# A change to a kernel

A Trainium2 kernel in raw Bass. Each change is traced through the code before it is run; then its result is given, and at the end why.

## The inputs

From the reference program:

~~~python
D_MODEL = 1024
BATCH = 1
SEQ = 256
DEPTH = 1
GLA_HEADS = 4
GLA_DK = D_MODEL // 16
GLA_DV = D_MODEL // 8
GLA_LOWRANK = 16
GLA_TAU = 16.0
GLA_CHUNK = 64
MOBA_HEADS = 4
MOBA_DH = 128
MOBA_BLOCK = 256
MOBA_TOPK = 3
MOBA_QCHUNK = 32
NUM_BUCKETS = 32
MAX_DISTANCE = 128
MAX_EXACT = NUM_BUCKETS // 2
D_FF = 2816
FFN_RES = 0.5
EPS = 1e-6
N_MOD = 9
GLA_QK_W = GLA_HEADS * GLA_DK
GLA_V_W = GLA_HEADS * GLA_DV
MOBA_W = MOBA_HEADS * MOBA_DH
IN_SIZES = (GLA_QK_W, GLA_QK_W, GLA_V_W, GLA_LOWRANK, GLA_V_W, MOBA_W, MOBA_W, MOBA_W, D_MODEL, D_MODEL)
IN_WIDTH = sum(IN_SIZES)
DEPTH_2 = 2
HEAD_DIM = 64
CONV_CH = 256
CONV_WIDTH = 3
HGRN_HEADS = 4
HGRN_DK = 64
HGRN_DV = 64
HGRN_QK = HGRN_HEADS * HGRN_DK
HGRN_WIDTH = HGRN_HEADS * HGRN_DV
CHUNK = 64
FOX_HEADS = 8
FOX_WIDTH = FOX_HEADS * HEAD_DIM
Q_BLOCK = 128
MIX_WIDTH = CONV_CH + HGRN_WIDTH + FOX_WIDTH
MIX_IN = sum(MIX_IN_SIZES)
MASK_VALUE = -1e30
_drawn_inputs = setup_inputs
def setup_inputs(seed=0):
    out = dict(first_inputs(seed))
    for name, value in second_inputs(seed + 1).items():
        if name != "x":
            out[name + "_2"] = value
    return out
def setup_inputs(seed=0):
    import zlib
    import numpy as np
    out = dict(_drawn_inputs(seed))
    spreads = {}
    factors = {'b_ada': 4.005,
     'norm_ff1': 4.383,
     'norm_mix': 2.799,
     'b_gla_lr': 5.848,
     'gla_norm': 6.442,
     'norm_ff2': 4.536,
     'ffn1_norm_2': 3.597,
     'hgrn_out_gain_2': 8.0,
     'fox_q_gain_2': 8.0,
     'fox_k_gain_2': 8.0,
     'ffn2_norm_2': 5.39}
    for name, (base, spread) in spreads.items():
        noise = np.random.default_rng([zlib.crc32(name.encode()), seed]).standard_normal(out[name].shape)
        drawn = base * np.exp(spread * noise) if base else spread * noise
        out[name] = __import__('jax').numpy.asarray(drawn.astype(out[name].dtype))
    for name, factor in factors.items():
        out[name] = (out[name] * factor).astype(out[name].dtype)
    return out
~~~

## The kernel

This version passes the check below. Parts that the changes do not touch are left out, as marked.

~~~python
from contextlib import ExitStack
import concourse.bass as bass
from concourse import mybir
import numpy as np
F32 = mybir.dt.float32
F32R = mybir.dt.float32r
U8 = mybir.dt.uint8
ALU = mybir.AluOpType
ACT = mybir.ActivationFunctionType
AX_X = mybir.AxisListType.X
P = 128
T = 256
TT = T // P
D = 1024
# ... lines 15 to 24 left out
PIECE = D
# ... lines 26 to 31 left out
TAU = 16.0
GLA_CHUNKS = [("lq", 0, "f"), ("lk", 256, "f"), ("lv0", 512, "t"), ("lv1", 768, "t"),
              ("aq0", 1552, "f"), ("aq1", 1808, "f"), ("ak0", 2064, "f"), ("ak1", 2320, "f"),
              ("av0", 2576, "t"), ("av1", 2832, "t"), ("g0", 1040, "f"), ("g2", 1296, "f")] + \
             [(f"g{4 + 2 * i}", 3088 + 256 * i, "f") for i in range(8)]
MIX_CHUNKS = [("g8", 1024, "f"), ("lq", 768, "f"), ("aq0", 1792, "f"), ("aq1", 2048, "f"),
              ("ak0", 2304, "f"), ("ak1", 2560, "f"), ("av0", 2816, "t"), ("g4", 0, "f"), ("av1", 3072, "t"),
              ("g6", 512, "f"), ("g12", 256, "f"), ("lv0", 1280, "t"), ("g0", 1536, "f")]
GLR_AT, GLR_N = 1024, 16
FF_AT, FF_N = 3328, 8
IN_CHUNKS = [GLA_CHUNKS, MIX_CHUNKS, MIX_CHUNKS]
ATT_HEADS = [4, 8, 8]
ATT_DH = [128, 64, 64]
# ... lines 45 to 50 stand in the diff
    def add(name, counts):
        first[name] = len(cols)
        cols.extend(counts)
    def ffn(i):
        add(f"up{i}", [SLOT] * KF)
        add(f"down{i}", [KF // 2 * P] * (2 * KD))
    ffn(0)
    add("in0", [SLOT] * len(GLA_CHUNKS))
    add("branch", [KD * P] * KD)
    add("out0", [SLOT] * 4)
    ffn(1)
    for layer in (1, 2):
        ffn(2 * layer)
        add(f"in{layer}", [SLOT] * len(MIX_CHUNKS))
        add(f"out{layer}", [SLOT] * 4)
# ... lines 66 to 92 left out
C_IDENT, C_ANTI, C_HEAD, C_CAUSAL = 0, 128, 256, 384
C_N = 512
def shape_constants():
    c = np.zeros((P, C_N), np.float32)
    i = np.arange(P)
    c[:, C_IDENT:C_IDENT + P] = np.eye(P)
# ... lines 99 to 118 left out
def build(nc, a, out):
    with ExitStack() as ctx:
        ctx.enter_context(nc.allow_non_contiguous_dma(reason="two vectors of a few elements"))
        def sb(name, shape, dt=F32):
            return ctx.enter_context(nc.sbuf_tensor(name, shape, dt))
        def sem(name):
            return ctx.enter_context(nc.semaphore(name))
        raw = sb("raw", [P, RING, SLOT])
        early = ExitStack()
        ada_first = early.enter_context(nc.sbuf_tensor("ada_first", [P, 2 * RING, SLOT], F32))
        early.close()
# ... lines 130 to 144 left out
        place_of_in_turn = ExitStack()
        mix_lo = place_of_in_turn.enter_context(nc.sbuf_tensor("mix_lo", [P, KD, T], F32R))
        place_of_in_turn.close()
        in_turn = sb("in_turn", [P, 2 * PIECE])
        ada_raw = in_turn[:].rearrange("p (a c) -> p a c", a=2)
        qz = in_turn[:].rearrange("p (a t) -> p a t", t=T)
        const = sb("const", [P, C_N])
        ones = sb("ones", [P, P])
        vec_a = sb("vec_a", [P, P])
        vec_b = sb("vec_b", [P, P])
        c_act = sb("c_act", [P, KD])
        mod = sb("mod", [P, ADA])
        gain = sb("gain", [P, 3, KD])
        half = sb("half", [P, 2 * KD])
        eps = sb("eps", [P, 1])
# ... lines 160 to 168 stand in the diff
        gain_f = sb("gain_f", [P, KD])
        wlr = sb("wlr", [P, KD, GLR_N])
        wlr_gain = sb("wlr_gain", [P, KD, GLR_N])
        ws = sb("ws", [P, 2, 2])
        wff = sb("wff", [P, 2, KD, FF_N])
# ... lines 174 to 180 stand in the diff
        lbt = sb("lbt", [P, 12])
        st_max = sb("st_max", [P, 2, 8])
        scratch = nc.dram_tensor("bias_by_distance", [4, 384], F32)
        intra = sb("intra", [P, 8, P])
        level_mask = sb("level_mask", [P, len(LEVELS) - 1, P], U8)
        toe = sb("toe", [P, 4, T])
        toe_row = toe[0:4, 0:2].rearrange("p a t -> p (a t)")[:, 0:384]
        sumsq_f, sq_f = toe[:, 0:2], toe[:, 2:4]
        rstd_f = toe[:, 1]
        qk_sq = toe
        second = ExitStack()
        ada_second = second.enter_context(nc.sbuf_tensor("ada_second", [P, KD, 2, D // 2], F32))
        second.close()
        def ada_half(half_, k):
            if half_:
                return ada_second[:, k]
            at = (2, 3, RING + 2, RING + 3)[k // 2]
            return ada_first[:, at, k % 2 * D:(k % 2 + 1) * D].rearrange("p (a c) -> p a c", a=2)
        hidden = ExitStack()
        hhi = hidden.enter_context(nc.sbuf_tensor("hhi", [P, KF, T], F32R))
        hlo = hidden.enter_context(nc.sbuf_tensor("hlo", [P, KF, T], F32R))
        hidden.close()
        lv = sb("lv", [P, TT, 512])
        place_of_aq_ak = ExitStack()
        mix_hi = place_of_aq_ak.enter_context(nc.sbuf_tensor("mix_hi", [P, KD, T], F32R))
        place_of_aq_ak.close()
        aq = sb("aq", [P, 4, T])
        ak = sb("ak", [P, 4, T])
        av = sb("av", [P, TT, 512])
        gat = sb("gat", [P, 20, T])
        lq, lk = gat[:, 16:18], gat[:, 18:20]
        mask_in = gat[:, 16:20].rearrange("p a t -> p (a t)")
        early_sum = [toe[:].rearrange("p (a b) t -> p a (b t)", a=2), intra[:].rearrange("p (a b) c -> p a (b c)", a=2)]
        piece_sums = [intra[:].rearrange("p a c -> p (a c)")] * 5 + [gat[:, 12:16].rearrange("p a t -> p (a t)")] * 2
# ... lines 215 to 217 left out
        cross = sb("cross", [P, 4, P])
        prob = sb("prob", [P, 384])
        prob_t = sb("prob_t", [P, 384])
        f_gate, f_log1p = [cross[0:8, 2 * i:2 * i + 2].rearrange("p a c -> p (a c)") for i in range(2)]
        negc = prob_t[0:8, 0:T]
        accs = ctx.enter_context(nc.psum_tensor("accs", [P, 1024], F32))
        psum = [ctx.enter_context(nc.psum_tensor(f"bank{i}", [P, 512], F32)) for i in range(2)]
        wide = ctx.enter_context(nc.psum_tensor("wide", [P, 1024], F32))
        ps_score = ctx.enter_context(nc.psum_tensor("ps_score", [P, 512], F32))
        ps_turn = ctx.enter_context(nc.psum_tensor("ps_turn", [P, 512], F32))
        acc = [accs[:, 0:512], accs[:, 512:1024]]
        ps_stat, ps_mod = psum
        def bank_pair(t):
            return (accs, wide)[t % 2][:].rearrange("p (a c) -> p a c", a=2)
        merged_hi = [hhi[:, (0, 2, 12, 14)[kk]:(0, 2, 12, 14)[kk] + 2] for kk in range(4)]
        merged_lo = [(hhi, hlo)[kk // 2][:, 16 + 2 * (kk % 2):18 + 2 * (kk % 2)] for kk in range(4)]
        ident = const[:, C_IDENT:C_IDENT + P]
# ... lines 235 to 242 stand in the diff
        chunk_used = sem("chunk_used")
        evacuated = sem("evacuated")
        silu_ready = sem("silu_ready")
        hid_ready = sem("hid_ready")
        hhi_ready = sem("hhi_ready")
        hlo_ready = sem("hlo_ready")
        ada_landed = [sem(f"ada_landed{i}") for i in range(2)]
        early_landed = [sem(f"early_landed{i}") for i in range(2 * KD)]
        early_mod = sem("early_mod")
        early_step = sem("early_step")
        masks_in, later, intra_clear = sem("masks_in"), sem("later"), sem("intra_clear")
        wff_ready = sem("wff_ready")
# ... lines 255 to 282 left out
        conv_ready, qz_clear = sem("conv_ready"), sem("qz_clear")
        lin_mixed = sem("lin_mixed")
        stat_f, rms_f, mean_f = sem("stat_f"), sem("rms_f"), sem("mean_f")
        normed = sem("normed")
        lk_ready = sem("lk_ready")
        l_ready = sem("l_ready")
        kexp_in, kexp_out = sem("kexp_in"), sem("kexp_out")
        diffs, decays = sem("diffs"), sem("decays")
        xqk_ready, level_ready, level_taken = sem("xqk_ready"), sem("level_ready"), sem("level_taken")
        lin_ready, lin_taken = sem("lin_ready"), sem("lin_taken")
        lin_sq, lin_stat, lin_rms = sem("lin_sq"), sem("lin_stat"), sem("lin_rms")
        gate_sig = sem("gate_sig")
        f_ready, f_taken, f_log, negc_ready = sem("f_ready"), sem("f_taken"), sem("f_log"), sem("negc_ready")
        scores_ready, max_ready, exp_ready = sem("scores_ready"), sem("max_ready"), sem("exp_ready")
        prob_ready, prob_turned, prob_t_ready = sem("prob_ready"), sem("prob_turned"), sem("prob_t_ready")
# ... lines 298 to 303 stand in the diff
        A_C, A_FF1, A_MIX, A_FF2, A_FIN, A_ADA = 0, 8, 16, 24, 32, 40
        A_GLAN, A_BGL, A_HG, A_FQ, A_FK = 112, 113, 115, 117, 119
        B_FF1, B_MIX, B_FF2, B_LB, B_CONV = 0, 16, 32, 48, 52
        A_ROWS, B_ROWS = 121, 64
        def rows(ap):
            return ap.rearrange("l (k c) -> (l k) c", c=P)
        small_loads = [
            (stage[A_C:A_C + 8, 0], rows(a["c"])), (stage[A_FF1:A_FF1 + 8, 0], rows(a["norm_ff1"])),
            (stage[A_MIX:A_MIX + 8, 0], rows(a["norm_mix"])), (stage[A_FF2:A_FF2 + 8, 0], rows(a["norm_ff2"])),
            (stage[A_FIN:A_FIN + 8, 0], a["norm_final"].rearrange("(k c) -> k c", c=P)),
            (stage[A_ADA:A_ADA + ADA, 0], rows(a["b_ada"])),
            (stage[A_GLAN:A_GLAN + 1, 0], a["gla_norm"]), (stage[A_BGL:A_BGL + 2, 0], rows(a["b_gla_lr"])),
        ]
        for at, name in ((A_HG, "hgrn_out_gain_2"), (A_FQ, "fox_q_gain_2"), (A_FK, "fox_k_gain_2")):
            small_loads += [(stage[at:at + 2, 0, 64 * i:64 * i + 64], a[name]) for i in range(2)]
# ... lines 319 to 342 left out
        def norm_gain(name):
# ... lines 344 to 346 left out
            at = {"up2": B_FF1, "in1": B_MIX, "up3": B_FF2, "up4": B_FF1 + 8, "in2": B_MIX + 8, "up5": B_FF2 + 8}[name]
            return vec_b[:, at:at + 8], zero8
# ... lines 349 to 394 left out
        block = ctx.enter_context(nc.Block())
        @block.sync
        def _(sp):
            def load(n, parts, it=0):
                sp.wait_ge(lo_ready, it * RING + n + 1)
                for dst, src in parts:
                    sp.dma_start(dst, src).then_inc(landed[n % RING], 16)
# ... lines 402 to 413 left out
            def ffn(i):
                n0 = FIRST[f"up{i}"]
                if i == 0:
                    load(n0 + 3, up_parts(i, n0 + 3, 3))
                with sp.Fori(1 if i == 0 else 0, KF // RING) as it:
                    for t in range(RING):
                        load(n0 + t, up_parts(i, n0 + t, t, it), it)
                for t in range(KF // RING * RING, KF):
                    load(n0 + t, up_parts(i, n0 + t, t))
                n0 = FIRST[f"down{i}"]
                with sp.Fori(0, 2 * KD // RING) as it:
                    for t in range(RING):
                        load(n0 + t, down_parts(i, n0 + t, t, it), it)
            def plain(w, n, at):
# ... lines 428 to 437 stand in the diff
                        v = kview(raw, (n0 + t) % RING, KD, P)
                        load(n0 + t, [(v[:, 4 * j:4 * j + 4],
                                       w[0, :, t * P:(t + 1) * P].rearrange("(k p) c -> p k c", p=P))
                                      for j, w in enumerate((a["w_br_gla"], a["w_br_moba"]))])
                n0 = FIRST[f"out{m}"]
                for t in range(4):
                    load(n0 + t, plain(out_w[m], n0 + t, 256 * t))
            for dst, src in small_loads[len(small_loads) // 2:]:
                sp.dma_start(dst, src).then_inc(small, 16)
            for half_ in range(2):
                for k in range(KD):
                    src = a["w_ada"][0, k * P:(k + 1) * P, 0:2 * D].rearrange("p (a c) -> p a c", a=2)
                    sp.dma_start(ada_half(half_, k), src[:, :, half_ * D // 2:(half_ + 1) * D // 2]
# ... lines 451 to 453 left out
            for dst, src in later_loads:
                sp.dma_start(dst, src).then_inc(later, 16)
# ... lines 456 to 463 left out
            for part, ks in enumerate(OUT_PARTS):
                c = slice(ks[0] * P, (ks[-1] + 1) * P)
                sp.wait_ge(out_taken, part + 1)
                sp.dma_start(out[0, :, c].rearrange("(a p) d -> p a d", p=P), staged[:, :, c]).then_inc(stored, 16)
            sp.wait_ge(stored, 16 * len(OUT_PARTS))
        @block.gpsimd
        def _(pool):
            link = Chain(pool, pool_done)
            def ada_load(j, it=0):
                if j >= 2:
                    pool.wait_ge(ada_step, it * RING + j - 1)
                k, at = j % KD, (2 + j // KD) * D
                src = a["w_ada"][0, k * P:(k + 1) * P, at:at + D] if isinstance(it, int) else \
                    a["w_ada"][0, k * P:(k + 1) * P, bass.ds(it * (RING * D // KD) + at, D)]
# ... lines 478 to 481 left out
            def level_diffs(m, l):
# ... lines 483 to 489 left out
                if s == P:
                    nc.gpsimd.tensor_copy(dr, br)
                    last = bl[:, :, s - 1:s].to_broadcast([P, 2, s])
                    ins = nc.gpsimd.tensor_tensor(dl, last, bl, ALU.subtract)
                else:
                    last = bl[:, :, s - 1:s].to_broadcast([P, 2 * T // (2 * s), s])
                    nc.gpsimd.tensor_tensor(dr, br, last, ALU.subtract)
                    ins = nc.gpsimd.tensor_tensor(dl, last, bl, ALU.subtract)
# ... lines 498 to 509 left out
            def conv(m):
                x_, c_, b_, y, tmp = gat[:, 4:6], gat[:, 6:8], gat[:, 12:14], u[:, 0:2], gat[:, 10:12]
                pool.wait_ge(evacuated, 2 + UNIT[f"in{m}"] + [name for name, _, _ in MIX_CHUNKS].index("g12") + 1)
                link(nc.gpsimd.tensor_tensor(x_, x_, c_, ALU.mult))
                def tap(w, hp):
                    at = B_CONV + 6 * (m - 1) + 2 * w + hp
                    return vec_b[:, at:at + 1]
                for hp in range(2):
                    link(nc.gpsimd.tensor_scalar(y[:, hp], x_[:, hp], tap(2, hp), 1.0, ALU.mult, ALU.mult))
                for w, back in ((1, 1), (0, 2)):
                    for hp in range(2):
                        link(nc.gpsimd.tensor_scalar(tmp[:, hp], x_[:, hp], tap(w, hp), 1.0, ALU.mult, ALU.mult))
                    link(nc.gpsimd.tensor_tensor(y[:, :, back:T], y[:, :, back:T], tmp[:, :, 0:T - back], ALU.add))
                nc.gpsimd.tensor_tensor(y, y, b_, ALU.mult).then_inc(conv_ready, 1)
# ... lines 524 to 530 stand in the diff
                        nc.gpsimd.memset(intra[:], 0.0).then_inc(intra_clear, 1)
                    l = s - LIN_FIRST[m]
                    if 1 <= l < len(LEVELS):
                        level_scale(m, l - 1)
                    if 0 <= l < len(LEVELS) - 1:
                        level_diffs(m, l)
                    if m == 0 and 1 <= s < 2 * KD - 1:
                        ada_load(5 * KD + 1 + s)
                if m:
                    conv(m)
            pool.dma_start(const[:], a["shape_constants"]).then_inc(consts, 16)
            pool.wait_ge(early_step, KD + 4)
            ada_load(0)
# ... lines 544 to 557 left out
        def _(act):
# ... lines 559 to 585 left out
            def square(name, m):
# ... lines 587 to 590 left out
                if name == "final":
                    nc.scalar.activation(sq_f[:, m % 2], h[:, m], ACT.Square,
                                         scale=vec_a[:, A_FIN + m:A_FIN + m + 1]).then_inc(squared_f, 1)
# ... lines 594 to 685 left out
            def mixer(m):
                n0, e0 = seg(f"in{m}")
                steps = STEPS[m]
                z, t_, l_ = gat[:, 8:10], gat[:, 4:6], gat[:, 6:8]
# ... lines 690 to 693 left out
                for s in range(steps):
# ... lines 695 to 698 left out
                    if s == (LIN_FIRST[m] - 1 if m else 1):
# ... lines 700 to 705 left out
                        if m:
                            link(nc.scalar.activation(gat[:, 12:14], z, ACT.Exp, scale=-1.0))
                            act.wait_ge(f_taken, m)
                            link(nc.scalar.activation(negc, f_gate, ACT.Abs))
                            link(nc.scalar.activation(negc, negc, ACT.Exp, scale=-1.0))
                        nc.scalar.activation(l_, t_, ACT.Ln, bias=1.0).then_inc(l_ready, 1)
                        if m:
                            for hp in range(2):
                                j = 2 * (m - 1) + hp
                                ins = nc.scalar.activation(gat[:, 14 + hp], gat[:, 12 + hp], ACT.Ln, bias=1.0,
                                                           scale=lb[:, j:j + 1])
                            ins.then_inc(l_ready, 1)
                            nc.scalar.activation(f_log1p, negc, ACT.Ln, bias=1.0).then_inc(f_log, 1)
# ... lines 719 to 721 left out
                    if m and s in (Q_AT + 1, K_AT + 1):
                        c = 2 * (m - 1) + (s == K_AT + 1)
                        for half_, ps in enumerate((ps_turn, ps_score)):
                            act.wait_ge(qk_summed, 2 * c + half_ + 1)
                            link(nc.scalar.activation(qk_sq[:, 2 * half_:2 * half_ + 2],
                                                      ps[:].rearrange("p (a t) -> p a t", a=2), ACT.Ln, bias=eps[:],
                                                      scale=1.0 / ATT_DH[m]))
                        nc.scalar.activation(qk_sq[:], qk_sq[:], ACT.Exp, scale=-0.5).then_inc(qk_root, 1)
# ... lines 730 to 753 left out
                    if m == 0 and s == LIN_OUT[m] + 2:
                        nc.scalar.activation(ds, gat[:, 0:w], ACT.Silu).then_inc(gate_sig, 1)
# ... lines 756 to 758 left out
                if m == 0:
                    act.wait_ge(evacuated, 2 + e0 + steps)
                    nc.scalar.activation(gat[:, 4:20], gat[:, 4:20], ACT.Sigmoid).then_inc(gate_sig, 1)
                else:
                    act.wait_ge(evacuated, 2 + e0 + steps)
                    nc.scalar.activation(ds, gat[:, 0:w], ACT.Silu).then_inc(gate_sig, 1)
# ... lines 765 to 786 left out
            nc.scalar.activation(c_act[:], vec_a[:, A_C:A_C + 8], ACT.Silu).then_inc(c_ready, 1)
            for k in range(KD):
                act.wait_ge(x_turned, k + 1)
                at = wide[:, k % 2 * 512:k % 2 * 512 + T]
                nc.scalar.copy(h[:, k], at)
                nc.scalar.activation(x_sq[k], at, ACT.Square).then_inc(x_taken, 1)
# ... lines 793 to 817 left out
        def _(dve):
            link = Chain(dve, dve_done)
            def split_lo(n, it=0):
                cols = COLS[n]
                dve.wait_ge(hi_ready, it * RING + n + 1)
                nc.vector.tensor_tensor(wlo[:, n % RING, 0:cols], raw[:, n % RING, 0:cols],
                                        whi[:, n % RING, 0:cols].bitcast(F32), ALU.subtract).then_inc(lo_ready, 1)
            def split_lo_half(n, side):
# ... lines 826 to 829 left out
                ins = nc.vector.tensor_tensor(wlo[:, n % RING, c], raw[:, n % RING, c], whi[:, n % RING, c].bitcast(F32),
                                              ALU.subtract)
# ... lines 832 to 836 left out
            def split_merged(kk):
                dve.wait_ge(uhi_ready, KD * SPLITS.index("out0") + 2 * kk + 2)
                nc.vector.tensor_tensor(merged_lo[kk], u[:, 2 * kk:2 * kk + 2], merged_hi[kk].bitcast(F32), ALU.subtract
                                        ).then_inc(ulo_ready, 2)
            def split_shift(name):
                shift = norm_gain(name)[1].unsqueeze(2)
                link(nc.vector.tensor_copy(uhi_shift[:, :, T:T + 1], shift))
                nc.vector.tensor_tensor(uhi_shift[:, :, T + 1:T + 2], shift, uhi_shift[:, :, T:T + 1].bitcast(F32),
                                        ALU.subtract).then_inc(shift_parts, 1)
            def gained_lo(q, g, k, it=0, per=0):
                dve.wait_ge(uhi_ready, it * per + KD * q + k + 1)
                nc.vector.scalar_tensor_tensor(out=tiles_of(ulo, k, it, per), in0=tiles_of(h, k, it, per),
                                               scalar=column(g, k, it, per),
                                               in1=tiles_of(uhi, k, it, per).bitcast(F32),
                                               op0=ALU.mult, op1=ALU.subtract).then_inc(ulo_ready, 1)
# ... lines 852 to 854 left out
            def norm(name, tiles=range(KD)):
                g, b = norm_gain(name)
                q = SPLITS.index("in0u" if name == "in0" else name)
                def low_part(k):
                    dve.wait_ge(uhi_ready, KD * q + k + 1)
                    nc.vector.scalar_tensor_tensor(out=ulo[:, k], in0=u[:, k], scalar=b[:, k:k + 1],
                                                   in1=uhi[:, k].bitcast(F32), op0=ALU.add, op1=ALU.subtract
# ... lines 862 to 875 left out
            def add_pair(name, count, p, it=0, signal=True):
# ... lines 877 to 880 left out
                ins = nc.vector.tensor_tensor(sums, sums, sq_pair, ALU.add)
                if name == "final":
                    dve.wait_ge(squared_f, it * 2 + count)
                    ins = nc.vector.tensor_tensor(sumsq_f, sumsq_f, sq_f, ALU.add)
# ... lines 885 to 888 left out
            def fold():
                return nc.vector.tensor_tensor(sumsq[:], sums[:, 0], sums[:, 1], ALU.add)
            def sums_done(name):
                if name == "final":
                    link(nc.vector.tensor_tensor(sumsq_f[:, 0], sumsq_f[:, 0], sumsq_f[:, 1], ALU.add))
                fold().then_inc(summed, 1)
            def by_token(n):
                return rstd[:, 0:T].unsqueeze(1).to_broadcast([P, n, T])
# ... lines 897 to 899 left out
            def final_norms():
                dve.wait_ge(stat_f, 1)
                link(nc.vector.tensor_scalar(sq_f[:, 0], ps_stat[:, 0:T], EPS, EPS * EPS * D, ALU.mult, ALU.add))
                nc.vector.tensor_tensor(sumsq_f[:, 0], ps_stat[:, T:2 * T], sq_f[:, 0], ALU.add).then_inc(mean_f, 1)
# ... lines 904 to 908 left out
            def early_sum_step(half_, k):
# ... lines 910 to 913 left out
                else:
                    dve.wait_ge(early_step, half_ * KD + k - first)
                    ins = nc.vector.scalar_tensor_tensor(out=dst, in0=ada_half(half_, k), scalar=c_act[:, k:k + 1],
                                                         in1=dst, op0=ALU.mult, op1=ALU.add)
                ins.then_inc(early_step, 1)
            def early_take(half_):
                def four(tile, at):
                    return tile[:, at:at + 2 * KD].rearrange("p (a k) -> p a k", a=2)[:, :, 4 * half_:4 * half_ + 4]
                g = gain[:, 0, 4 * half_:4 * half_ + 4]
                dve.wait_ge(early_mod, half_ + 1)
                link(nc.vector.tensor_tensor(four(mod, 0), four((ps_mod, ps_turn)[half_], 0), four(vec_a, A_ADA), ALU.add))
                link(nc.vector.tensor_scalar(g, four(mod, 0)[:, 1], 1.0, None, ALU.add))
                ins = nc.vector.tensor_tensor(g, g, vec_a[:, A_FF1 + 4 * half_:A_FF1 + 4 * half_ + 4], ALU.mult)
# ... lines 927 to 931 left out
            def ada_sum(j, it=0):
# ... lines 933 to 939 left out
                else:
                    dve.wait_ge(ada_step, it * RING + j)
                    ins = nc.vector.scalar_tensor_tensor(out=dst, in0=w, scalar=c_act[:, k:k + 1], in1=dst,
                                                         op0=ALU.mult, op1=ALU.add)
                ins.then_inc(ada_step, 1)
            def group_take(g, it=0):
                lo = (2 + g) * KD
                if isinstance(it, int):
                    dst, bias = mod[:, lo:lo + KD], vec_a[:, A_ADA + lo:A_ADA + lo + KD]
                else:
                    dst = mod[:, bass.ds(it * RING + lo, KD)]
                    bias = vec_a[:, bass.ds(it * RING + A_ADA + lo, KD)]
                dve.wait_ge(mod_ready, it + 2 * (g + 3))
                nc.vector.tensor_tensor(dst, ps_mod[:, 0:KD], bias, ALU.add).then_inc(mod_taken, 1)
            def gain_make(j, at):
                link(nc.vector.tensor_scalar(gain[:, j], mod[:, (3 * j + 1) * KD:(3 * j + 2) * KD], 1.0, None, ALU.add))
                nc.vector.tensor_tensor(gain[:, j], gain[:, j], vec_a[:, at:at + 8], ALU.mult).then_inc(mods, 1)
            def ffn(i, first_scale=None):
                n0, e0 = seg(f"up{i}")
                def step(t, it=0):
# ... lines 960 to 967 left out
                    else:
# ... lines 969 to 982 left out
                        if i == 1:
                            ins = nc.vector.scalar_tensor_tensor(out=pair[:, 1], in0=pair[:, 1], scalar=ws[:, t % 2, 1:2],
                                                                 in1=pair[:, 0], op0=ALU.add, op1=ALU.mult)
# ... lines 986 to 990 left out
                    nc.vector.tensor_tensor(tiles_of(hlo, t, it, RING), src, tiles_of(hhi, t, it, RING).bitcast(F32),
                                            ALU.subtract).then_inc(hlo_ready, 1)
# ... lines 993 to 1004 left out
                if i == 0:
                    dve.wait_ge(toe_psum, 1)
                    nc.vector.tensor_tensor(toe_row, ps_turn[0:4, 0:384], prob_t[0:4, :], ALU.add
                                            ).then_inc(toe_sb, 1)
                    dve.wait_ge(later, 16 * len(later_loads))
                    for l in range(2):
                        g = vec_b[:, B_MIX + 8 * l:B_MIX + 8 * l + 8].unsqueeze(2).to_broadcast([P, KD, FF_N])
# ... lines 1012 to 1020 left out
                def down(t, it=0):
# ... lines 1022 to 1025 left out
                    else:
# ... lines 1027 to 1035 left out
                        if i == 2:
                            nc.vector.scalar_tensor_tensor(out=hm, in0=hm, scalar=column(vec_a[:, A_FIN:A_FIN + 8], m, it, 2),
# ... lines 1038 to 1040 left out
                        nc.vector.scalar_tensor_tensor(out=hm, in0=acc[(e0 + m) % 2][:, 0:T], scalar=gm, in1=hm,
                                                       op0=ALU.mult, op1=ALU.add).then_inc(evacuated, 1)
# ... lines 1043 to 1059 left out
            def log_gates(m):
                z, l_, la, t_ = gat[:, 8:10], gat[:, 6:8], gat[:, 10:12], gat[:, 4:6]
                dve.wait_ge(l_ready, [1, 2, 4][m])
                link(nc.vector.scalar_tensor_tensor(out=la, in0=z, scalar=0.0, in1=l_, op0=ALU.min, op1=ALU.subtract))
                if m:
                    dve.wait_ge(l_ready, 2 * m + 1)
                    link(nc.vector.tensor_tensor(la, la, gat[:, 14:16], ALU.add))
                for hp in range(2):
                    for tt in range(TT):
                        v = la[:, hp, tt * P:(tt + 1) * P]
                        ins = nc.vector.tensor_tensor_scan(bcum[:, hp, tt * P:(tt + 1) * P], v, v, 0.0, ALU.add, ALU.bypass)
                ins.then_inc(bcum_ready, 1)
                if m:
                    nc.vector.scalar_tensor_tensor(out=t_, in0=z, scalar=0.0, in1=l_, op0=ALU.max, op1=ALU.add
                                                   ).then_inc(kexp_in, 1)
            def keys(m):
                dve.wait_ge(kexp_out, m)
                for hp in range(2):
                    j = 2 * (m - 1) + hp
                    nc.vector.tensor_scalar(lk[:, hp], lk[:, hp], lb[:, 4 + j:5 + j], None, ALU.mult
                                            ).then_inc(lk_ready, 1)
            def forget_gates(m):
# ... lines 1082 to 1092 stand in the diff
                    dve.wait_ge(intra_clear, 1)
                if l == 0:
                    ins = nc.vector.tensor_copy(cross[:], wide[:].rearrange("p (a b c) -> p a b c", b=2, c=P)[:, :, 0])
                elif LEVELS[l]:
                    s_ = LEVELS[l]
                    where = later_half(level_mask[:, l - 1], s_).unsqueeze(1).to_broadcast([P, 4, P // (2 * s_), s_])
                    for j in range(2):
                        into = intra[:, 4 * j:4 * j + 4].rearrange("p a (n b s) -> p a n b s", b=2, s=s_)[:, :, :, 1]
                        ins = nc.vector.copy_predicated(into, where, wide[:, 512 * j:512 * j + 256].rearrange(
                            "p (a n s) -> p a n s", a=4, s=s_))
                else:
                    ins = nc.vector.copy_predicated(intra[:], level_mask[:, l - 1].unsqueeze(1).to_broadcast([P, 8, P]),
                                                    wide[:].rearrange("p (a c) -> p a c", c=P))
# ... lines 1106 to 1120 left out
                c = sum(ATT_HEADS[:m]) + t
                dve.wait_ge(att_ready, c + 1)
                if m == 0:
                    ins = nc.vector.tensor_copy(u[:, 4 + t], ps_stat[:, T:2 * T])
                else:
                    q = slice(64 * (t % 2), 64 * (t % 2) + 64)
                    ins = nc.vector.tensor_copy(u[q, 4 + t // 2], ps_stat[q, T:2 * T])
                ins.then_inc(att_taken, 1)
            def qk_square(m, tile):
                nc.vector.tensor_tensor(qk_sq[:, 0:2], tile[:, 0:2], tile[:, 0:2], ALU.mult).then_inc(qk_squared, 1)
                nc.vector.tensor_tensor(qk_sq[:, 2:4], tile[:, 2:4], tile[:, 2:4], ALU.mult).then_inc(qk_squared, 1)
            def qk_norm(m, j):
# ... lines 1133 to 1140 stand in the diff
                for b in range(2):
                    r = slice(64 * b, 64 * b + 64)
# ... lines 1143 to 1148 stand in the diff
                ps = acc[(e0 + s) % 2][:].rearrange("p (a t) -> p a t", a=2)
                dve.wait_ge(chunk_used, RING + n0 + s + 1)
                v = nc.vector
                if name == "lq":
                    dst = lq
                elif name == "lk":
                    dst = lk
                elif name[:2] in ("lv", "av"):
                    c = 256 * int(name[2])
                    dst = (lv if name[0] == "l" else av)[:, :, c:c + 256]
                elif name[:2] in ("aq", "ak"):
                    c = 2 * int(name[2])
                    dst = (aq if name[1] == "q" else ak)[:, c:c + 2]
                else:
                    c = int(name[1:])
                    dst = gat[:, c:c + 2]
# ... lines 1165 to 1176 left out
                elif m == 0:
                    factor = {"aq": ATT_DH[0] ** -0.5}.get(name[:2], 1.0)
# ... lines 1179 to 1192 left out
            def lin_gate(m, lin, xs, ds):
                at = A_GLAN if m == 0 else A_HG + m - 1
                dve.wait_ge(lin_rms, m + 1)
                link(nc.vector.scalar_tensor_tensor(out=lin, in0=lin, scalar=vec_a[:, at:at + 1], in1=xs,
# ... lines 1197 to 1199 left out
            def split_mixed_lo(m, pairs):
                q = SPLITS.index("branch" if m == 0 else f"out{m}")
                for kk in pairs:
                    c = slice(2 * kk, 2 * kk + 2)
                    dve.wait_ge(uhi_ready, KD * q + 2 * PAIRS[m].index(kk) + 2)
                    nc.vector.tensor_tensor(mix_lo[:, c], u[:, c], mix_hi[:, c].bitcast(F32), ALU.subtract
                                            ).then_inc(ulo_ready, 2)
            def mixer(m):
# ... lines 1208 to 1212 left out
                for s in range(STEPS[m]):
                    if m and s == 0:
# ... lines 1215 to 1218 left out
                        link(nc.vector.tensor_tensor(f_gate, ps_score[0:8, 0:T], rstd[0:8, 0:T], ALU.mult))
                        nc.vector.tensor_scalar(f_gate, f_gate, fbias[:, m - 1:m], None, ALU.add
                                                ).then_inc(f_taken, 1)
                        continue
                    if m == 0 and s == 0:
# ... lines 1224 to 1229 left out
                        nc.vector.tensor_scalar(glr, glr, ws_glr, None, ALU.add).then_inc(dve_glr, 1)
                        norm("in0", range(4))
                        dve.wait_ge(pe_z, 1)
                        for hp in range(2):
                            ins = nc.vector.tensor_scalar(gat[:, 8 + hp], ps_score[:, hp * T:(hp + 1) * T],
                                                          vec_a[:, A_BGL + hp:A_BGL + hp + 1], None, ALU.add)
# ... lines 1236 to 1241 left out
                    if m and s in (Q_AT, K_AT):
                        dve.wait_ge(evacuated, 2 + e0 + s)
                        qk_square(m, aq if s == Q_AT else ak)
# ... lines 1245 to 1277 left out
                if m == 0:
                    n0, e0 = seg("branch")
                    dve.wait_ge(gate_sig, 2)
                    for t in range(KD):
# ... lines 1282 to 1286 left out
                        nc.vector.tensor_tensor(u[:, t], ps[:, 0:T], gat[:, 4 + t], ALU.mult)
                        ins = nc.vector.tensor_tensor(silu[:, t % 2], ps[:, T:2 * T], gat[:, 12 + t], ALU.mult)
                        ins.then_inc(evacuated, 1)
                        dve.wait_ge(evacuated, 2 + e0 + t + 1)
                        ins = nc.vector.tensor_tensor(u[:, t], u[:, t], silu[:, t % 2], ALU.add)
# ... lines 1292 to 1307 left out
                for t in range(4):
                    dve.wait_ge(chunk_used, RING + n0 + t + 1)
                    ps = acc[(e0 + t) % 2]
                    if m == 0:
                        for j in range(2):
                            g = mod[:, 5 * KD + 2 * t + j:5 * KD + 2 * t + j + 1]
                            ins = nc.vector.scalar_tensor_tensor(out=h[:, 2 * t + j], in0=ps[:, j * T:(j + 1) * T],
                                                                 scalar=g, in1=h[:, 2 * t + j],
                                                                 op0=ALU.mult, op1=ALU.add)
                    else:
                        ins = nc.vector.tensor_tensor(h[:, 2 * t:2 * t + 2], ps[:].rearrange("p (a t) -> p a t", a=2),
                                                      h[:, 2 * t:2 * t + 2], ALU.add)
                    ins.then_inc(evacuated, 1)
                    for k in (2 * t, 2 * t + 1):
                        gained_lo(SPLITS.index(FOLLOWS[f"out{m}"]), next_gain(f"out{m}"), k)
                    if t == 0 and m:
                        split_ahead(n0 + 1)
                    if t in (1, 2):
                        split_ahead(n0 + t + 1)
                    if t < 3:
                        add_pair(name, t + 1, t)
                add_pair(name, 4, 3, signal=False)
                sums_done(name)
            dve.sem_inc(lo_ready, RING)
            dve.sem_inc(evacuated, 2)
# ... lines 1333 to 1340 stand in the diff
            nc.vector.tensor_copy(vec_a[:, 0:A_ROWS], ps_score[:, 0:A_ROWS])
            ins = nc.vector.tensor_copy(vec_b[:, 0:B_ROWS], ps_score[:, P:P + B_ROWS])
            ins.then_inc(vec_ready, 1)
            dve.wait_ge(vec_ready, 1)
            link(nc.vector.tensor_scalar(vec_a[:, A_FQ:A_FQ + 2], vec_a[:, A_FQ:A_FQ + 2], ATT_DH[1] ** -0.5, None,
                                         ALU.mult))
            dve.wait_ge(c_ready, 1)
            for k in range(KD):
                early_sum_step(0, k)
            root("up0")
            for k in (DIRECT, DIRECT + 1):
                early_sum_step(1, k)
# ... lines 1353 to 1367 left out
            link(nc.vector.tensor_tensor(lbt[:, 0:2], l0, lbt[:, 8:10], ALU.subtract))
            nc.vector.tensor_tensor(lbt[:, 2:4], l1, lbt[:, 8:10], ALU.subtract).then_inc(lb_in, 1)
            dve.wait_ge(lb_exp, 1)
            link(nc.vector.tensor_tensor(lbt[:, 8:10], lbt[:, 4:6], lbt[:, 6:8], ALU.add))
# ... lines 1372 to 1374 left out
            link(nc.vector.tensor_tensor(lb[:, 0:2], lbt[:, 0:2], lbt[:, 0:2], ALU.subtract))
            link(nc.vector.tensor_tensor(lb[:, 2:4], lbt[:, 0:2], lbt[:, 2:4], ALU.add))
            link(nc.vector.tensor_tensor(lb[:, 2:4], lb[:, 2:4], lbt[:, 0:2], ALU.subtract))
            link(nc.vector.tensor_scalar(lb[:, 0:4], lb[:, 0:4], 0.0, 1.0, ALU.max, ALU.min))
            link(nc.vector.tensor_scalar(lb[:, 4:8], lb[:, 0:4], -1.0, 1.0, ALU.mult, ALU.add))
            link(nc.vector.tensor_tensor(gain_f[:], vec_a[:, A_FIN:A_FIN + 8], vec_b[:, B_FF1:B_FF1 + 8], ALU.mult))
# ... lines 1381 to 1388 left out
        def _(pe):
# ... lines 1390 to 1406 left out
            def first_tiles(n, dst, waits, parted=(KD - 2, None)):
                at, between = parted
                vh, vl = kview(whi, n % RING, KD, 256), kview(wlo, n % RING, KD, 256)
                for ks in (range(at), range(at, KD)):
# ... lines 1411 to 1478 left out
            def early_column(half_, j):
                at = j // 4 * KD + 4 * half_ + j % 4
                return (ps_mod, ps_turn)[half_][:, at:at + 1]
# ... lines 1482 to 1572 left out
            def level_column(hd, tt):
                return (4 * (hd % 2) + 2 * (hd // 2) + tt) * P
            def level_scores(m, l):
# ... lines 1576 to 1581 left out
                for hd in range(4):
                    r, hp = slice(64 * (hd % 2), 64 * (hd % 2) + 64), hd // 2
                    key = xqk[:, l % 2] if s else lk
                    query = xqk[:, l % 2] if s else lq
                    if l == 0:
                        j = level_column(hd, 0)
                        ins = mm(wide[:, j:j + P], key[r, hp, 0:P], query[r, hp, P:T], start=True, stop=True)
                    elif s:
                        for tt in range(TT):
                            c = slice(tt * P, (tt + 1) * P)
                            j = 512 * (hd % 2) + (2 * (hd // 2) + tt) * (P // 2)
                            ins = mm(wide[:, j:j + P // 2].rearrange("p (n s) -> p n s", s=s), key[r, hp, c],
                                     later_half(query[r, hp, c], s), start=True, stop=True)
                    else:
                        for tt in range(TT):
                            c = slice(tt * P, (tt + 1) * P)
                            j = level_column(hd, tt)
                            ins = mm(wide[:, j:j + P], key[r, hp, c], query[r, hp, c], start=True, stop=True)
                ins.then_inc(level_ready, 1)
            def lin_out(m):
                dv = LIN_DV[m]
                pe.wait_ge(level_taken, (m + 1) * len(LEVELS))
                for hd in range(4):
                    vals = [lv[:, tt, hd * dv:(hd + 1) * dv] for tt in range(TT)]
                    if m == 0:
                        dst = wide[:, hd * T:(hd + 1) * T]
                    else:
                        dst = wide[64 * (hd % 2):64 * (hd % 2) + 64, hd // 2 * T:(hd // 2 + 1) * T]
                    j = level_column(hd, 0) // P
# ... lines 1611 to 1614 left out
            def lin_norm(m):
                pe.wait_ge(lin_sq, m + 1)
                w = LIN_DV[m] * 4 // P
                xs = xqk[:].rearrange("p a b t -> p (a b t)")
                for j in range(w // 2):
                    ins = mm(wide[:, j * 512:(j + 1) * 512], ones[:] if m == 0 else same_head,
                             xs[:, j * 512:(j + 1) * 512], start=True, stop=True)
                ins.then_inc(lin_stat, 1)
            def att_scores(m, t):
                c = sum(ATT_HEADS[:m]) + t
                if c:
                    pe.wait_ge(exp_ready, 2 * c if t == 0 or m == 0 else 2 * c - 2)
# ... lines 1627 to 1645 stand in the diff
                c = sum(ATT_HEADS[:m]) + t
                pe.wait_ge(prob_ready, c + 1)
                if c:
                    pe.wait_ge(prob_t_ready, c)
                for j in range(3):
                    ins = nc.tensor.transpose(ps_turn[:, j * P:(j + 1) * P], prob[:, j * P:(j + 1) * P], ident)
                ins.then_inc(prob_turned, 1)
            def att_out(m, t):
                c = sum(ATT_HEADS[:m]) + t
                dh = ATT_DH[m]
                pe.wait_ge(prob_t_ready, c + 1)
                if c:
# ... lines 1658 to 1673 left out
            def qk_stat(m, j):
                c = 2 * (m - 1) + j
                for half_, ps in enumerate((ps_turn, ps_score)):
                    pe.wait_ge(qk_squared, 2 * c + half_ + 1)
                    mm(ps[:], same_head, qk_sq[:].rearrange("p k t -> p (k t)")[:, 512 * half_:512 * half_ + 512],
# ... lines 1679 to 1765 left out
            pe.sem_inc(chunk_used, RING)
            pe.wait_ge(consts, 16)
            pe.wait_ge(small, 16 * len(small_loads))
            nc.tensor.transpose(ps_score[:, 0:A_ROWS], stage[0:A_ROWS, 0], const[0:A_ROWS, C_IDENT:C_IDENT + A_ROWS])
            nc.tensor.transpose(ps_score[:, P:P + B_ROWS], stage[0:B_ROWS, 1],
                                const[0:B_ROWS, C_IDENT:C_IDENT + B_ROWS]).then_inc(turned_a, 1)
            pe.wait_ge(x_in, 16)
            xt = u[:].rearrange("p k t -> p (k t)")
            pe.sem_inc(mod_ready, 4)
            pe.wait_ge(set_up, 4)
            for k in range(KD + 2):
                if k >= 2:
                    pe.wait_ge(x_taken, k - 1)
                if k < KD:
                    for tt in range(TT):
                        at = k % 2 * 512 + tt * P
                        ins = nc.tensor.transpose(wide[:, at:at + P],
# ... lines 1783 to 1819 left out
~~~

## The check

Each version is built for the chip and then run in the instruction-level simulator with its race detector on. The run must end, and the outputs must be finite and agree with the reference within bounds. A version can fail by a data race, a semaphore race, a deadlock, NaN or inf, wrong values, a read of memory that it has not written, or a refusal by the build. The simulator fills memory that was never written with NaN and refuses most reads of bytes that still belong to an earlier tile.

## Change 1, to the kernel above

~~~diff
--- before.py
+++ after.py
@@ -45,6 +45,7 @@
 ATT_FIRST = [10, 7, 7]
 LIN_DV = [128, 64, 64]
 Q_AT, K_AT = 4, 6
+GATES_BEHIND = 10
 LIN_AT = [0, 2, 2]
 def chunk_columns():
     cols, first = [], {}
@@ -160,9 +161,6 @@
         zero8 = sb("zero8", [P, KD])
         half8 = sb("half8", [P, KD])
         sumsq = sb("sumsq", [P, T])
-        place_of_sq = ExitStack()
-        negc_parts = place_of_sq.enter_context(nc.sbuf_tensor("negc_parts", [P, T], F32R))
-        place_of_sq.close()
         sq = sb("sq", [P, T])
         stage = sq[:].rearrange("p (a c) -> p a c", a=2)
         rstd = sb("rstd", [P, T + TT])
@@ -174,7 +172,7 @@
         wgl = sb("wgl", [GLR_N, 256])
         rel = sb("rel", [NUM_BUCKETS, 4])
         fbias = sb("fbias", [8, 2])
-        pick_parts = sb("pick_parts", [P, 8], F32R)
+        unused = sb("unused", [P, 8])
         ident_r = sb("ident_r", [P, P], F32R)
         causal_r = sb("causal_r", [P, P], F32R)
         lb = sb("lb", [P, 8])
@@ -235,8 +233,12 @@
         anti = const[:, C_ANTI:C_ANTI + P]
         same_head = const[:, C_HEAD:C_HEAD + P]
         causal = const[:, C_CAUSAL:C_CAUSAL + P]
-        def pick(hd):
-            return pick_parts[:, hd:hd + 1].to_broadcast([P, P])
+        ak_even = [gat[:, 2:4], gat[:, 14:16]]
+        ak_odd = aq
+        def keyed(hd):
+            if hd % 2:
+                return qz[:, hd], ak_odd[:, hd // 2]
+            return qz[0:65, hd], ak_even[hd // 4][0:65, hd // 2 % 2]
         landed = [sem(f"landed{i}") for i in range(RING)]
         hi_ready = sem("hi_ready")
         lo_ready = sem("lo_ready")
@@ -298,6 +300,7 @@
         att_ready, att_taken = sem("att_ready"), sem("att_taken")
         toe_psum, toe_sb, toe_out, toe_in = sem("toe_psum"), sem("toe_sb"), sem("toe_out"), sem("toe_in")
         qk_squared, qk_summed, qk_root, qk_normed = sem("qk_squared"), sem("qk_summed"), sem("qk_root"), sem("qk_normed")
+        aq_free, gates_in = sem("aq_free"), sem("gates_in")
         lb_in, lb_exp = sem("lb_in"), sem("lb_exp")
         out_turned, out_taken, stored = sem("out_turned"), sem("out_taken"), sem("stored")
         dve_done, act_done, pool_done = sem("dve_done"), sem("act_done"), sem("pool_done")
@@ -428,10 +431,18 @@
                 v = kview(raw, n % RING, KD, 256)
                 src = w[:, at:at + 256].rearrange("(k p) c -> p k c", p=P)
                 return [(v[:, 4 * j:4 * j + 4], src[:, 4 * j:4 * j + 4]) for j in range(2)]
+            def gate_rows(m):
+                sp.wait_ge(negc_ready, m)
+                sp.wait_ge(aq_free, m)
+                for hd in range(8):
+                    row = ak_odd[0:1, hd // 2] if hd % 2 else ak_even[hd // 4][64:65, hd // 2 % 2]
+                    sp.dma_start(row, negc[hd:hd + 1]).then_inc(gates_in, 16)
             def mixer(m):
                 n0 = FIRST[f"in{m}"]
                 for s, (_, at, _) in enumerate(IN_CHUNKS[m]):
                     load(n0 + s, plain(in_w[m], n0 + s, at))
+                    if m and s == GATES_BEHIND:
+                        gate_rows(m)
                 if m == 0:
                     n0 = FIRST["branch"]
                     for t in range(KD):
@@ -524,7 +535,11 @@
             def mixer(m):
                 if m:
                     pool.wait_ge(evacuated, 2 + UNIT[f"up{2 * m}"] + 1)
-                    nc.gpsimd.memset(in_turn[:], 0.0).then_inc(qz_clear, 1)
+                    by_head = qz.rearrange("p (a b) t -> p a b t", b=2)
+                    link(nc.gpsimd.memset(in_turn[:], 0.0))
+                    link(nc.gpsimd.memset(by_head[64:65, :, 0], 1.0))
+                    link(nc.gpsimd.memset(by_head[0:1, :, 1], 1.0))
+                    pool.sem_inc(qz_clear, 1)
                 for s in range(STEPS[m]):
                     if m == 0 and s == 2:
                         pool.wait_ge(mod_ready, 2 * (4 + 3))
@@ -1082,11 +1097,7 @@
                 dve.wait_ge(f_log, m)
                 link(nc.vector.tensor_scalar(f_gate, f_gate, 0.0, None, ALU.min))
                 link(nc.vector.tensor_tensor(f_gate, f_log1p, f_gate, ALU.subtract))
-                nc.vector.tensor_scalar(negc_parts[:], const[:, 0:T], 0.0, None, ALU.mult)
-                link(nc.vector.tensor_tensor_scan(negc, f_gate, f_gate, 0.0, ALU.add, ALU.bypass))
-                link(nc.vector.tensor_copy(negc_parts[0:8], negc))
-                nc.vector.tensor_tensor(negc_parts[32:40], negc, negc_parts[0:8].bitcast(F32), ALU.subtract
-                                        ).then_inc(negc_ready, 1)
+                nc.vector.tensor_tensor_scan(negc, f_gate, f_gate, 0.0, ALU.add, ALU.bypass).then_inc(negc_ready, 1)
             def level_take(m, l):
                 dve.wait_ge(level_ready, m * len(LEVELS) + l + 1)
                 if m == 0 and l == 1:
@@ -1133,8 +1144,13 @@
                 dve.wait_ge(qk_root, 2 * (m - 1) + j + 1)
                 at = (A_FQ if j == 0 else A_FK) + m - 1
                 if j:
-                    nc.vector.scalar_tensor_tensor(out=ak[:], in0=ak[:], scalar=vec_a[:, at:at + 1], in1=qk_sq[:],
-                                                   op0=ALU.mult, op1=ALU.mult).then_inc(qk_normed, 1)
+                    for i in range(2):
+                        nc.vector.scalar_tensor_tensor(out=ak_even[i][0:64], in0=ak[0:64, 2 * i:2 * i + 2],
+                                                       scalar=vec_a[0:64, at:at + 1], in1=qk_sq[0:64, 2 * i:2 * i + 2],
+                                                       op0=ALU.mult, op1=ALU.mult)
+                        nc.vector.scalar_tensor_tensor(out=ak_odd[64:128, 2 * i:2 * i + 2], in0=ak[64:128, 2 * i:2 * i + 2],
+                                                       scalar=vec_a[64:128, at:at + 1], in1=qk_sq[64:128, 2 * i:2 * i + 2],
+                                                       op0=ALU.mult, op1=ALU.mult).then_inc(qk_normed, 1)
                     return
                 dve.wait_ge(qz_clear, m)
                 by_head = qz.rearrange("p (a b) t -> p a b t", b=2)
@@ -1143,6 +1159,7 @@
                     ins = nc.vector.scalar_tensor_tensor(out=by_head[r, :, b], in0=aq[r], scalar=vec_a[r, at:at + 1],
                                                          in1=qk_sq[r], op0=ALU.mult, op1=ALU.mult)
                     link(ins)
+                dve.sem_inc(aq_free, 1)
             def take(m, s):
                 n0, e0 = seg(f"in{m}")
                 name, _, kind = IN_CHUNKS[m][s]
@@ -1333,8 +1350,6 @@
             for tile, value in ((ones, 1.0), (eps, EPS), (zero8, 0.0), (half8, 0.5)):
                 nc.vector.memset(tile[:], value).then_inc(set_up, 1)
             dve.wait_ge(consts, 16)
-            nc.vector.tensor_tensor(pick_parts[:], const[:, C_IDENT:C_IDENT + 8], const[:, C_IDENT + 32:C_IDENT + 40],
-                                    ALU.add)
             nc.vector.tensor_copy(ident_r[:], ident)
             nc.vector.tensor_copy(causal_r[:], causal).then_inc(set_up, 1)
             dve.wait_ge(turned_a, 1)
@@ -1627,19 +1642,19 @@
                 if m == 0:
                     q, k = aq[:, t], ak[:, t]
                 else:
-                    q, k = qz[:, t], ak[:, t // 2]
+                    q, k = keyed(t)
                 ps = score_bank(m, t)
                 if m == 0 and t == 0:
                     pe.wait_ge(toe_in, 16)
                 if m and t == 0:
-                    pe.wait_ge(qk_normed, m)
-                    pe.wait_ge(negc_ready, m)
+                    pe.wait_ge(gates_in, 8 * 16 * m)
+                if m and t % 4 == 0:
+                    pe.wait_ge(qk_normed, 2 * (m - 1) + t // 4 + 1)
                 for dst, qs, n in ((ps[:, 0:P], slice(0, P), P), (ps[:, P:3 * P], slice(P, T), T)):
                     mm(dst, q[:, qs], k[:, 0:n], start=True, stop=False)
                     if m == 0:
                         ins = mm(dst, anti, toe[:, t, T - n:T], start=False, stop=True)
                     else:
-                        mm(dst, pick(t), negc_parts[:, 0:n], start=False, stop=False)
                         ins = mm(dst[:, n - P:n], ident_r[:], causal_r[:], start=False, stop=True)
                 ins.then_inc(scores_ready, 1)
             def att_turn(m, t):
~~~

### Trace

1. Hunks in the diff's order.
 - New constant `GATES_BEHIND = 10`.
 - `negc_parts` (an F32R overlay on `sq`) goes; `sq` keeps its own allocation.
 - `pick_parts` becomes `unused`, same bytes.
 - `pick(hd)` gives way to `ak_even` (`gat[:, 2:4]`, `gat[:, 14:16]`), `ak_odd` (`aq`) and `keyed(hd)`.
 - Semaphores `aq_free` and `gates_in` are added.
 - SP gains `gate_rows(m)`: eight one-row DMAs from `negc` into key rows.
 - Pool now does three linked memsets of `qz`, then `sem_inc(qz_clear, 1)`.
 - `forget_gates` signals `negc_ready` on the scan itself.
 - `qk_norm(m, 1)` writes four partial outputs and increments `qk_normed` twice; `qk_norm(m, 0)` ends with `sem_inc(aq_free, 1)`.
 - The `pick_parts` setup goes. `att_scores` drops the `pick(t)` matmul and waits on `gates_in` and the new `qk_normed` values.

2. Algebra. For head 0, `keyed(0)` is `qz[0:65, 0]` with `ak_even[0][0:65, 0]`. Rows 0-63 hold q and k; row 64 holds 1.0 and negc. The product is q·k + negc[key], which is what `pick(t)` against `negc_parts` supplied. For head 1, rows 64-127 hold q and k and row 0 is 1.0 against negc. Rows 1-63 of `qz` are zero against old raw q in `aq`. Could those old rows be NaN? `take` wrote them for every partition from projection results before `qk_square` read them, so they are written and finite for finite projections. Zero times them is zero.

3. Head indices. DVE for i=0 writes tiles 0,1 to `gat[0:64, 2:4]`; for i=1, tiles 2,3 to `gat[0:64, 14:16]`. Heads 0,2,4,6 read (0,0),(0,1),(1,0),(1,1), so pair tiles 0,1,2,3. Odd heads 1,3,5,7 read `aq` tiles 0,1,2,3. `gate_rows` uses the same expressions with row 64 or row 0. The mapping agrees.

4. Pool memsets. `by_head[64:65, :, 0]` covers even heads and `by_head[0:1, :, 1]` odd heads. The full clear is linked first, so zeros cannot land after ones. Does `pool.sem_inc` fire before the last memset ends? A sequencer increment is not a completion signal by itself, but the last memset is inside `link`. `conv` applies `link` to a producer and then issues a bare consumer, so `link` is used as a completion wait straight after its instruction; its body is left out. The DVE writes to `qz` in `qk_norm(m, 0)` take rows 0-63 of b=0 and 64-127 of b=1, leaving the ones alone.

5. `aq` reuse. Raw q is read by the j=0 instructions, each linked, then `dve.sem_inc(aq_free, 1)`. SP waits `aq_free >= m` before writing row 0. DVE itself writes `ak_odd[64:128]` later, after those links. DMA takes partition 0 and DVE 64-127, disjoint. For even heads DMA takes partition 64 and DVE 0-63, disjoint too.

6. `negc` lives in `prob_t[0:8, 0:T]`. Previously a copy was taken; now DMA reads it asynchronously. Can the softmax overwrite `prob_t` first? `prob_t` is filled after `prob_turned`, which follows scores, and `att_scores(m, 0)` waits `gates_in >= 128*m`. Eight DMAs of 16 make exactly 128, so the full count proves every source row was read and every destination row landed. For m=2 the target is 256, and the second batch needs `negc_ready >= 2`. No partial count of another batch can meet either wait.

7. `forget_gates`. The scan's input `f_gate` is linked just before. With its own link gone, the next DVE instruction may follow the scan with no wait; the printed consumer of `negc` is SP, gated by `negc_ready` attached to the scan. A later `level_take` write to `cross` could overlap the scan's read of `f_gate`, but the DVE is strict FIFO and the Trainium skill describes the next operation not starting until the pipe empties. That closes the read-before-write order.

8. `qk_normed`. For m=1 the values are 1 after i=0 and 2 after i=1; t=0 waits 1, t=4 waits 2. For m=2: 3 and 4. The even-half write has no increment but stands directly in front of the incremented odd-half one on the strict FIFO DVE. The PE waits agree. Inputs `ak[0:64]` and `qk_sq[0:64]` start in the same quadrant, and so do the 64:128 pair, so the hang condition for two SBUF inputs is not met.

9. Does SP close a cycle? `gate_rows` follows `load(n0 + 10)`, which waits `lo_ready >= n0 + 11`. The priming of RING is 4 by the load of `n0 + 3` and the Fori from 1, so chunk `n0 + 6` must have been split. Attention begins at `ATT_FIRST` 7, and PE there needs chunks 0-7 already split or being split ahead, which does not depend on the scores. The old code made the same PE point wait for `negc_ready`, so that value is producible without later chunks. Chunks 11 and 12 and the out loads then wait, besides `lo_ready`, only for `negc_ready` and `aq_free`. No cycle appears.

10. Lifetime of `gat`. MIX chunks fill g8, g4, g6, g12, g0, so tiles 2-3 have no printed user for m≥1. Tiles 14-15 take the ACT `Ln` results, read by `log_gates` into `la`. Could the DMA write row 64 before that read? ACT does those `Ln`s before `f_log`, so the write side is ordered. `log_gates` uses `gat[:, 4:8]` as temporaries, and chunk g4 replaces tile 4 at index 7, so it belongs before that take and before the key normalisation. The exact call sites of `log_gates` and `forget_gates` are left out.

11. Lifetime of `aq` at its end. `mix_hi` tiles 0-3 lie over `aq`; previously `aq` was dead after the query norm, now tiles 2-3 live until heads 5 and 7 are scored. Pair 1 of `mix_hi` would clobber them if split early. That pair holds the linear output, which needs all levels, `lin_norm` and `lin_gate`, a long chain. Pair 0 covers heads 1 and 3. The ACT call sites and `PAIRS` are left out, so this stays an unverified risk.

12. Legality. 65-partition operands start at 0; the memsets start at 0 and 64; the DMAs are same-dtype SBUF rows on SP. The removed `pick_parts` instruction carried no increment, so `set_up` counts stay. `negc_parts` shared bytes with `sq` only.

13. Weighing. Indexing, counts, ordering of the gate rows and SP progress all close. The riskiest new access is PE reading `ak_odd` in `aq`: its filling is closed by `pe.wait_ge(gates_in, 8 * 16 * m)` and the `qk_normed` wait, while its later reuse as `mix_hi` rests on lines not printed. The forecast is a pass, with a data race as the main alternative.

Verdict before the run: it passes the check (chance of passing: 71 in 100).

### Result

The version failed with a data race.

~~~text
RaceCondition: Single-core race (core 0)
WRITE(cross) without proper synchronization with prior op READ(cross) which is DVE instruction #769, but this WRITE is only synchronized with DVE instructions through #768.
Prior Instruction I-5148 : DVE TensorScalarPtr wait:S[dve_done]>=55 out=[dt.float32@prob_t_set:[[384, 8], [1, 256]]] in=[dt.float32@cross_set:[[512, 8], [1, 256]], 0, dt.float32@cross_set:[[512, 8], [1, 256]]] op0=AluOpType.add reverse0=False op1=AluOpType.bypass reverse1=False apply_transpose=False is_tensor_scalar_addr=False is_scalar_tensor_tensor=True is_tensor_tensor_scan=True negate_second_output=False  update:S[negc_ready]++1
Current Instruction I-5154 : DVE TensorCopy wait:S[level_ready]>=10 out=[dt.float32@cross_set:[[512, 128], [1, 512]]] in=[dt.float32@wide_set:[[1024, 128], [256, 4], [1, 128]]]  update:S[level_taken]++1
~~~

## Trying a fix

The message reports a DVE `TensorCopy` writing `cross` in `level_take(1, 0)` while the `tensor_tensor_scan` in `forget_gates(1)`, DVE instruction #769, still counts as reading it. `f_gate` lies in `cross[0:8, 0:2]`. The copy waits `level_ready>=10`, which is `m * len(LEVELS) + l + 1` with nine levels, and is ordered only through #768. Step 7 of the trace names this pair but takes DVE queue order as enough; completion needs a counted wait. The change set it off by taking `link` off the scan and deleting the linked copy behind it. The DVE must observe the scan's completion before it goes on. The scan already increments `negc_ready`, so a wait for `m` there also covers later DVE writes to `prob_t`, where `negc` lies. The uncounted even-half writes in `qk_norm` precede a counted one, as elsewhere, and need nothing.

~~~diff
--- before.py
+++ after.py
@@ -1099,4 +1099,5 @@
                 link(nc.vector.tensor_tensor(f_gate, f_log1p, f_gate, ALU.subtract))
                 nc.vector.tensor_tensor_scan(negc, f_gate, f_gate, 0.0, ALU.add, ALU.bypass).then_inc(negc_ready, 1)
+                dve.wait_ge(negc_ready, m)
             def level_take(m, l):
                 dve.wait_ge(level_ready, m * len(LEVELS) + l + 1)
~~~

`negc_ready` rises once per mixer with `m` of 1 or 2, so waiting for `m` covers exactly this scan, and every later write to `cross` follows it. The scan's own increment meets the wait, so no deadlock or count shift arises, and no space is added. The remaining risk is a fault hidden behind this one: `mix_hi` tiles 0 to 3 overlie `aq`, whose reuse rests on left-out lines. That keeps the forecast a moderate pass. Chance of passing: 68 in 100.

The patched version passed the check.

The pass confirms that a DVE wait on the scan's completion removes the report and that no second fault showed behind it; the patched version was not run on a chip. The patch cures the fault and keeps the whole change. It gives up only the freedom of the DVE instructions between the scan and the next `cross` write to go on before the scan completes, which the old `link` did not allow either.

## Why change 1 failed

Issue order on the DVE does not count as synchronization: a DVE write must be ordered by a wait or an explicit drain after an earlier DVE read of the same bytes, even on this one engine. That issue order does not count comes from the message. Before the change, `link` on the scan supplied that wait.

Harm on a chip is unclear: the Trainium skill (VectorE: DVE Perf Modes) measures a same-engine read after write going stale without a semaphore, which is not this write after a read.

The trace in hindsight. Step 7 went wrong in closing the pair with strict FIFO and the pipe drain. That is an engine timing argument, and no semaphore in the printed code carried it. The same Trainium skill page calls the DRAIN a start-to-start gap, not a data-visibility fence, and says that an instruction that is not held starts earlier. Searching for a DVE wait on `negc_ready` would have found none: the only printed one is `sp.wait_ge(negc_ready, m)`, besides the wait of PE that the change removed.

Step 8 uses the same FIFO argument for the even-half write without an increment. The patched version keeps that form and the check accepted it, for there an increment on the odd-half write follows, and PE waits for it. The early `mix_hi` reuse feared in step 11 is also unchanged by the patch, and no race was reported there.

To carry over. When a change takes a same-engine completion wait such as `link` off an instruction and signals another engine instead, list every buffer that instruction reads as well as writes. For each, find a semaphore wait that covers the instruction's completion, or an explicit drain, before the next overwrite on its own engine, and for a buffer that it writes also before the next read there. The wait may count a later instruction's increment, as in step 8; on the DVE queue order alone does not satisfy this checker.
